# A change to a kernel

A Trainium2 kernel in raw Bass. Each change is traced through the code before it is run; then its result is given, and at the end why.

## The inputs

From the reference program:

~~~python
D_MODEL = 1024
BATCH = 1
SEQ = 512
DEPTH = 2
GRID_W = 64
CTX_LEN = 256
HEAD_DIM = 64
N_Q_HEADS = 8
N_KV_HEADS = 2
Q_GROUP = N_Q_HEADS // N_KV_HEADS
ATTN_W = N_Q_HEADS * HEAD_DIM
KV_W = N_KV_HEADS * HEAD_DIM
POOL_WINDOWS = (2, 4, 8, 16)
N_POOL_GROUPS = len(POOL_WINDOWS)
POOL_W = D_MODEL // 2
POOL_GROUP_W = POOL_W // N_POOL_GROUPS
CONV_W = D_MODEL // 2
CONV_K = 31
N_BRANCHES = 3
Q_END = ATTN_W
K_END = Q_END + KV_W
V_END = K_END + KV_W
P_END = V_END + POOL_W
C_END = P_END + 2 * CONV_W
IN_W = C_END + N_BRANCHES * D_MODEL
D_FF = -(-8 * D_MODEL // (3 * 256)) * 256
Q_BLOCK = 128
ROPE_THETA = 10000.0
EPS = 1e-6
kernel_name = 'hybrid_gqa_pool_conformer_prefix_dit'
_drawn_inputs = setup_inputs
def setup_inputs(seed: int = 0) -> dict:
    key = jax.random.key(seed)
    ks = jax.random.split(key, 32)
    f32 = jnp.float32
    D = D_MODEL
    def nrm(k, shape, scale):
        return jax.random.normal(k, shape, f32) * scale
    return {
        'x': nrm(ks[0], (BATCH, SEQ, D), 1.0),
        'c': nrm(ks[1], (BATCH, D), 1.0),
        'ctx': nrm(ks[2], (BATCH, CTX_LEN, D), 1.0),
        'c_ctx': nrm(ks[3], (D,), 1.0),
        'w_ada': nrm(ks[4], (DEPTH, D, 6 * D), 0.5 * D ** -0.5),
        'b_ada': nrm(ks[5], (DEPTH, 6 * D), 0.01),
        'g_pre1': 1.0 + nrm(ks[6], (DEPTH, D), 0.05),
        'g_post1': 1.0 + nrm(ks[7], (DEPTH, D), 0.05),
        'g_pre2': 1.0 + nrm(ks[8], (DEPTH, D), 0.05),
        'g_post2': 1.0 + nrm(ks[9], (DEPTH, D), 0.05),
        'w_in': nrm(ks[10], (DEPTH, D, IN_W), D ** -0.5),
        'q_norm': 1.0 + nrm(ks[11], (DEPTH, HEAD_DIM), 0.05),
        'k_norm': 1.0 + nrm(ks[12], (DEPTH, HEAD_DIM), 0.05),
        'w_attn_o': nrm(ks[13], (DEPTH, ATTN_W, D), ATTN_W ** -0.5),
        'pool_w': nrm(ks[14], (DEPTH, N_POOL_GROUPS, POOL_GROUP_W, POOL_GROUP_W), POOL_GROUP_W ** -0.5),
        'pool_scale': 1.0 + nrm(ks[15], (DEPTH, POOL_W), 0.05),
        'w_pool_o': nrm(ks[16], (DEPTH, POOL_W, D), POOL_W ** -0.5),
        'conv_dw': nrm(ks[17], (DEPTH, CONV_K, CONV_W), CONV_K ** -0.5),
        'conv_b': nrm(ks[18], (DEPTH, CONV_W), 0.01),
        'conv_ln_g': 1.0 + nrm(ks[19], (DEPTH, CONV_W), 0.05),
        'conv_ln_b': nrm(ks[20], (DEPTH, CONV_W), 0.01),
        'w_conv_o': nrm(ks[21], (DEPTH, CONV_W, D), CONV_W ** -0.5),
        'w_out': nrm(ks[22], (DEPTH, D, D), D ** -0.5),
        'w_ffn_in': nrm(ks[23], (DEPTH, D, 2 * D_FF), D ** -0.5),
        'w_ffn_out': nrm(ks[24], (DEPTH, D_FF, D), D_FF ** -0.5),
    }
def setup_inputs(seed=0):
    import zlib
    import numpy as np
    out = dict(_drawn_inputs(seed))
    spreads = {}
    factors = {'ctx': 4.27,
     'b_ada': 2.752,
     'g_post1': 2.727,
     'g_post2': 2.798,
     'q_norm': 8.0,
     'k_norm': 8.0,
     'pool_scale': 3.311,
     'conv_b': 8.0,
     'conv_ln_g': 4.166,
     'conv_ln_b': 28.013}
    for name, (base, spread) in spreads.items():
        noise = np.random.default_rng([zlib.crc32(name.encode()), seed]).standard_normal(out[name].shape)
        drawn = base * np.exp(spread * noise) if base else spread * noise
        out[name] = __import__('jax').numpy.asarray(drawn.astype(out[name].dtype))
    for name, factor in factors.items():
        out[name] = (out[name] * factor).astype(out[name].dtype)
    return out
~~~

## The kernel

This version passes the check below. Parts that the changes do not touch are left out, as marked.

~~~python
from contextlib import ExitStack
import numpy as np
import concourse.bass as bass
from concourse import mybir
F32 = mybir.dt.float32
F32R = mybir.dt.float32r
ACT = mybir.ActivationFunctionType
ALU = mybir.AluOpType
AX = mybir.AxisListType
P = 128
D = 1024
KT = D // P
CTX, LAT = 256, 512
T = CTX + LAT
LAYERS = 2
HD = 64
HEADS = 8
KV = 2
EPS = 1e-6
BR = 4
# ... lines 21 to 23 left out
D_FF = 2816
FT = D_FF // P
GROUPS = (8, 8, 6)
# ... lines 27 to 33 stand in the diff
    FF_IN.append(_s)
# ... lines 35 to 50 stand in the diff
V_QN, V_KN, V_PS, V_DW = 80, 81, 82, 86
V_CB = V_DW + BR * TAPS
V_LG, V_LB = V_CB + BR, V_CB + 2 * BR
# ... lines 54 to 56 left out
TT = T // P
# ... lines 58 to 60 left out
GC, GL = HALF, HALF + CTX + HALF
GW = GL + LAT + HALF
CW = GW - 2 * HALF
# ... lines 64 to 73 stand in the diff
    return 8
def build(nc, io, known):
    noted = {}
    class Tally:
        def __init__(self, name):
            self.name, self.sem, self.n = name, ctx.enter_context(nc.semaphore(name)), 0
            tallies[name] = self
        def up(self, *name):
            self.n += 1
            if name:
                assert name not in noted, name
                noted[name] = (self.name, self.n)
            return self.sem, 1
        def ago(self, back=0):
            return self.sem, max(self.n - back, 1)
    tallies = {}
    def seen(*name):
        if name not in known:
            assert not known, name
            return tallies["rounded"].sem, 1
        tally, value = known[name]
        return tallies[tally].sem, value
    ctx = ExitStack()
    with ctx:
# ... lines 98 to 107 left out
        x, pt0h, pt0l, cg, cacc, ct, ml = overlay(
            "region_x", 4 * BR * (GW + CW) + 32,
            [("x", [KT, T], F32)],
            [("pt0h", [6, LAT], F32R), ("pt0l", [6, LAT], F32R)],
            [("conv_in", [BR, GW], F32), ("conv_acc", [BR, CW], F32)],
            [("conv_norm", [BR, T], F32)],
            [("merged_l", [KT, T], F32R)])
        pt1h, pt1l, acc, ada_first = overlay(
            "region_acc", 4 * KT * T,
            [("pt1h", [6, LAT], F32R), ("pt1l", [6, LAT], F32R)],
            [("acc", [KT, T], F32)],
            [("ada_first", [ADA_SLOTS, KT * P], F32)])
# ... lines 120 to 134 left out
        hh, hl, y_tmp = overlay(
            "region_h", 2 * half,
            [("h_h", [KT, T], F32R), ("h_l", [KT, T], F32R)],
            [("y_tmp", [6, T], F32)])
        gsq, xgy, gsq_sum, xgy_sum = y_tmp[:, 0:2], y_tmp[:, 2:4], y_tmp[:, 4], y_tmp[:, 5]
# ... lines 140 to 142 left out
        t1, t2, t3 = (sb(n, [800]) for n in ("t1", "t2", "t3"))
# ... lines 144 to 148 left out
        gain = sb("gain", [LAYERS, 4, KT, 2])
# ... lines 150 to 154 left out
        A = [psf[:, 0:1024], psf[:, 1024:2048]]
        B = psf[:, 2048:3072]
        O = psf[:, 3072:3584]
        DD = psf[:, 3584:4096]
        OD, ODs = psf[:, 3072:4096], (O, DD)
# ... lines 160 to 172 left out
        x_loaded = [sem(f"x_loaded{k}") for k in range(KT)]
        rounded, split, used = Tally("rounded"), sem("split"), sem("used")
        ada_sum = Tally("ada_sum")
        ada_dot = Tally("ada_dot")
        pe_done = Tally("pe_done")
        act_tmp = Tally("act_tmp")
        act_hi = Tally("act_hi")
        act_out = Tally("act_out")
        dve_tmp = Tally("dve_tmp")
# ... lines 182 to 187 left out
        def chunks(lo):
            return ([(0, CTX, 1)] if lo == 0 else []) + [(CTX, T, 0)]
        def at(w, c0, c1):
            return w[:, 256 + c0:256 + c1]
# ... lines 192 to 227 left out
        def key_rows(ap, unit):
            h, q0, nk, q, nq, b = unit
# ... lines 230 to 236 stand in the diff
            return ns[:, (0, 1, 4, 5)[k % 4]]
        def norm_tile(n):
# ... lines 239 to 277 left out
        def _(pool):
# ... lines 279 to 289 left out
            def x_times(ly, st, lo, j):
                x_old = xm if st == "post1" else x
                if st == "post1":
                    pool.wait_ge(x_loaded[j], 16 * (ly + 2))
                pool.wait_ge(*seen("gy", ly, st, j))
                if j >= 2:
                    pool.wait_ge(*seen("vadd", ly, st, j - 2))
                out = xgy[:, j % 2, lo:T] if j else xgy_sum[:, lo:T]
                nc.gpsimd.tensor_tensor(out, x_old[:, j, lo:T], acc[:, j, lo:T], ALU.mult).then_inc(
                    *pool_norm.up("xgy", ly, st, j))
            def add_x(ly, st, lo, k):
                x_old = xm if st == "post1" else x
                if st == "post1":
                    pool.wait_ge(x_loaded[k], 16 * (ly + 2))
                pool.wait_ge(*seen("rt", ly, st, k))
                nc.gpsimd.tensor_tensor(x[:, k, lo:T], x_old[:, k, lo:T], acc[:, k, lo:T], ALU.add).then_inc(
                    *pool_norm.up("x", ly, st, k))
# ... lines 307 to 318 left out
            for ly in range(LAYERS):
                lo = lo_of(ly)
                for j in range(KT):
# ... lines 322 to 329 stand in the diff
                    for j in range(KT):
# ... lines 331 to 340 stand in the diff
                    split_run(at_s, LAYERS * SLABS)
                    for k in pool_last:
                        add_x(ly, "post2", lo, k)
        @block.tensor
        def _(pe):
            last_use = {}
            def take(w, *name):
# ... lines 348 to 354 stand in the diff
                    pe.wait_ge(split, s + 1)
# ... lines 356 to 361 stand in the diff
                                    at(out, c0, c1), w[:, s % RING, b * P:(b + 1) * P], m[:, kt, c0:c1],
                                    start=(kt == 0 and n == 0), stop=(kt == n_k - 1 and n == 2))
                        kt += 1
                    ins.then_inc(used, 1)
            def gemm_pair(outs, slabs, k_ready, cols):
                n_k, kt = sum(nb for _, _, nb in slabs), 0
# ... lines 368 to 392 left out
                    ins = nc.tensor.matmul(at(B if w == "B" else OD, c0, c1), mat, src(c0, c1), start=True, stop=True)
                ins.then_inc(*pe_done.up(*name))
            def token_sums(src, lo, kind, start=True, stop=True):
                for t in range(lo // P, TT):
                    first, last = t == lo // P, t == TT - 1
                    ins = nc.tensor.matmul(token_sum(kind, TOK[kind] + t, 1), src[:, t * P:(t + 1) * P], ones[:, 0:1],
                                           start=start and first, stop=stop and last)
                return ins
# ... lines 401 to 406 left out
            def spread(lo, kind, *name, heads=1, w="B"):
# ... lines 408 to 413 left out
                        ins = nc.tensor.matmul(at(B if w == "B" else OD, t * P, (t + 1) * P)[h * rows:(h + 1) * rows],
                                               token_rs[:, c:c + 1].to_broadcast([P, rows]), ident,
                                               start=True, stop=True)
                ins.then_inc(*pe_done.up("spread", *name))
            def square_sum(ly, st, lo, k):
                pe.wait_ge(*seen("sq2", ly, st, k))
                ins = token_sums(square(k), lo, st, start=(k == 0), stop=(k == KT - 2))
                ins.then_inc(*pe_done.up("sqsum", ly, st, k))
                noted[("stat", ly, st)] = noted[("sqsum", ly, st, k)]
# ... lines 423 to 437 stand in the diff
                shift_tile(k)
                shift_tile(k + 1)
                square_sum(0, "pre1", 0, k)
            pe.wait_ge(*seen("free", "ada", 0, 0))
            for ly in range(LAYERS):
                s0 = ly * SLABS
                lo = lo_of(ly)
                cols, full = chunks(lo), chunks(0)
# ... lines 446 to 534 left out
                for j in range(1, BR):
                    s = s0 + S_CONV + 2 * j
                    take(0, "cgate", ly, j)
                    gemm(A[0], [(s, 8)], hh, hl, cols)
# ... lines 539 to 561 stand in the diff
                    if j == 4:
                        pe.wait_ge(*seen("cqsum", ly))
# ... lines 564 to 576 stand in the diff
                    for f in range(f0, f0 + nf):
                        s = s0 + FF_IN[g] + 2 * (f - f0)
# ... lines 579 to 586 left out
                        gemm(A[1], [(s + 1, 8)], hh, hl, cols)
                    s = s0 + FF_OUT[g]
# ... lines 589 to 595 stand in the diff
        def _(act):
            nxt = [0]
# ... lines 598 to 608 left out
            def result_of(s):
                rounds(s + RING - 1)
                act.wait_ge(used, s + 1)
# ... lines 612 to 622 left out
            def h_high(ly, st, lo, shift, store=False):
                late, tile = lows_of(ly, st), norm_tile if (ly, st) == (0, "pre1") else scaled_tile
                for k in range(KT):
# ... lines 626 to 635 left out
                    if k in late:
                        act.wait_ge(*act_tmp.ago())
                        ins = nc.scalar.activation(hh[:, k, lo:T], t[:, lo:T], ACT.Copy)
                    ins.then_inc(*act_hi.up("hh", ly, st, k))
            def y_squares(ly, st, lo, j, src, scale):
                if j >= 2:
# ... lines 642 to 660 stand in the diff
                ins.then_inc(*act_tmp.up("gy", ly, st, j))
            act.dma_start(cvec[:], io["c"]).then_inc(const_loaded, 16)
            act.dma_start(vec[:], io["vec"]).then_inc(const_loaded, 16)
            act.dma_start(const[:], io["const"]).then_inc(const_loaded, 16)
            for k in range(KT):
                act.dma_start(x[:, k, :], io["x"][:, k, :]).then_inc(x_loaded[k], 16)
            act.wait_ge(const_loaded, 16 * 3)
            nc.scalar.activation(silu_c[:], cvec[:], ACT.Tanh, scale=0.5).then_inc(*act_tmp.up("ctanh"))
# ... lines 669 to 672 left out
            for ly in range(LAYERS):
                s0 = ly * SLABS
                lo = lo_of(ly)
                cols, full = chunks(lo), chunks(0)
# ... lines 677 to 769 left out
                def branch(b):
                    for j in range(KT):
                        s = s0 + (S_P0, S_P2)[b // 2] + 2 * j
                        result_of(s)
                        if j >= 2:
                            act.wait_ge(*seen("free", "value", ly, b, j - 2))
                        tt = (t1, t3)[j % 2]
                        nc.scalar.activation(tt[:, lo:T], at(A[0], lo, T), ACT.Tanh, scale=0.5).then_inc(
                            *act_out.up("free", "gate", ly, b, j))
                        rounds(s + RING)
                        if b == 2:
                            act.wait_ge(*seen("macc", ly, j))
                            nc.scalar.activation(mh[:, j, lo:T], acc[:, j, lo:T], ACT.Copy).then_inc(
# ... lines 783 to 790 stand in the diff
                            u0 = UC if s else UL
# ... lines 792 to 798 stand in the diff
                            u0 = UC if s else UL
                            ins = nc.scalar.activation(dh[:, c0:c1], d[:, u0:u0 + c1 - c0], ACT.Copy)
                        ins.then_inc(*act_hi.up("dh", ly, g))
                    else:
                        nc.scalar.activation(yph[:, g, lo:T], at(A[1], lo, T), ACT.Copy,
                                             scale=vec[:, ly, V_PS + g:V_PS + g + 1]).then_inc(
                            *act_hi.up("yph", ly, g))
                def ln_y():
                    act.wait_ge(*seen("taps", ly))
                    for j in range(BR):
                        for c0, c1, s in cols:
                            src = 0 if s or ly else GL - GC
# ... lines 811 to 821 left out
                def ln_act(j):
# ... lines 823 to 825 left out
                    nc.scalar.activation(ct[:, j, lo:T], ct[:, j, lo:T], ACT.Identity,
                                         scale=vec[:, ly, V_LG + j:V_LG + j + 1],
                                         bias=vec[:, ly, V_LB + j:V_LB + j + 1]).then_inc(*act_tmp.up())
                    act.wait_ge(*act_tmp.ago())
                    nc.scalar.activation(cacc[:, 2 + j % 2, lo:T], ct[:, j, lo:T], ACT.Tanh,
                                         scale=0.5).then_inc(*act_tmp.up("cth", ly, j))
                    act.wait_ge(*seen("cm", ly, j))
# ... lines 833 to 845 stand in the diff
                        ln_sq()
                    elif j == 3:
# ... lines 848 to 852 left out
                act.wait_ge(used, s0 + S_OUT)
                for k in range(KT):
                    act.dma_start(xm[:, k, lo:T], (io["x"] if ly == 0 else io["xs"])[:, k, lo:T]).then_inc(
                        x_loaded[k], 16)
                for j in range(KT):
                    result_of(s0 + S_OUT + j)
                    if j == 0:
                        act.wait_ge(*seen("ml", ly, KT - 1))
# ... lines 861 to 868 stand in the diff
                f0 = 0
                for g, nf in enumerate(GROUPS):
                    for f in range(f0, f0 + nf):
# ... lines 872 to 875 left out
                        nc.scalar.activation(t1[:, lo:T], at(A[0], lo, T), ACT.Tanh, scale=0.5).then_inc(
# ... lines 877 to 882 left out
                    for j in range(KT):
                        result_of(s0 + FF_OUT[g] + j)
                        if g == 0:
                            nc.scalar.activation(acc[:, j, lo:T], at(A[j % 2], lo, T), ACT.Copy).then_inc(
                                *act_out.up("free", "ffo", ly, g, j))
# ... lines 888 to 896 stand in the diff
                    for k in range(KT):
                        act.wait_ge(*seen("x", ly, "post2", k))
# ... lines 899 to 901 left out
        def _(dve):
            v = nc.vector
            def link(ins, tally, *name):
                ins.then_inc(*tally.up(*name))
                dve.wait_ge(*tally.ago())
            def variance(kind, first, cols, n, *name):
                dve.wait_ge(*seen("stat", *name))
                c = TOK[kind] + first
                buf = token_rs[:, c:c + cols]
                link(v.tensor_scalar(buf, token_sum(kind, c, cols), 1.0 / n, EPS, ALU.mult, ALU.add), dve_tmp)
                link(v.reciprocal(buf, buf), dve_tmp, "var", *name)
# ... lines 913 to 934 left out
            def y_add(ly, st, lo, j):
                dve.wait_ge(*seen("ysq", ly, st, j))
                if j:
                    v.tensor_tensor(t3[:, lo:T], t3[:, lo:T], (t1, t2)[j % 2][:, lo:T], ALU.add).then_inc(
                        *dve_tmp.up("yadd", ly, st, j))
# ... lines 940 to 947 stand in the diff
                    noted[("vadd", ly, st, 0)] = noted[("xgy", ly, st, 0)]
# ... lines 949 to 963 stand in the diff
                    dve.wait_ge(*seen("gy", ly, st, KT - 1))
                v.tensor_tensor(acc[:, k, lo:T], acc[:, k, lo:T], at(B, lo, T), ALU.mult).then_inc(
# ... lines 966 to 978 stand in the diff
                dve.wait_ge(*seen("stat", *nxt))
                r = token_rs[:, TOK[st] + t0:TOK[st] + TT]
                old, new = x_sq[:, 0, t0:TT], x_sq[:, 1, t0:TT]
                link(v.tensor_tensor(new, token_sum("gsq", TOK["gsq"] + t0, n), r, ALU.mult), dve_tmp)
                link(v.scalar_tensor_tensor(out=new, in0=token_sum("xgy", TOK["xgy"] + t0, n), scalar=2.0, in1=new,
                                            op0=ALU.mult, op1=ALU.add), dve_tmp)
                link(v.tensor_tensor(new, new, r, ALU.mult), dve_tmp)
                link(v.tensor_tensor(old, old, new, ALU.add), dve_tmp)
# ... lines 987 to 1006 stand in the diff
                    for c0, c1, s in chunks(lo):
                        ins = v.scalar_tensor_tensor(
                            out=scaled_tile(k)[:, c0:c1], in0=x[:, k, c0:c1],
# ... lines 1010 to 1019 stand in the diff
            def last_residual(ly, st, lo):
                for k in range(KT):
                    post_scale(ly, st, lo, k)
                    if k not in pool_last:
                        dve.wait_ge(*dve_tmp.ago())
                        v.tensor_tensor(x[:, k, lo:T], x[:, k, lo:T], acc[:, k, lo:T], ALU.add).then_inc(
                            *dve_tmp.up("x", ly, st, k))
            def modulation(ly, g):
                m = mod[:, ly, 8 * g:8 * g + 8, :]
                b = vec[:, ly, V_BADA + 8 * g:V_BADA + 8 * g + 8]
                first = ly == 0 and g == 0
                if first:
                    dve.wait_ge(*seen("ada", 8 * g + 7))
                src = DD[:, 0:16].rearrange("p (t s) -> p t s", s=2) if first else m
# ... lines 1034 to 1056 left out
            def ada_step(*step):
                if step not in ADA_STEPS:
                    return
                for k in (ADA_STEPS[step][0], ADA_STEPS[step][0] + 1):
                    dve.wait_ge(ada_loaded[k % 2], 16 * ((k - ADA_START) // 2 + 1))
                    ada_dots(k, ada_raw[:, k % 2, :], OD)
                    if k % KT == KT - 1:
                        modulation(k // ADA, k % ADA // KT)
# ... lines 1065 to 1084 left out
            for ly in range(LAYERS):
# ... lines 1086 to 1171 left out
                def tap(j, t, shift):
                    w = vec[:, ly, V_DW + j * TAPS + t:V_DW + j * TAPS + t + 1]
                    src = cg[:, j, shift + a0:shift + CW]
# ... lines 1175 to 1177 left out
                for j in range(BR):
# ... lines 1179 to 1189 left out
                    dve.wait_ge(*dve_out.ago())
                    link(v.tensor_scalar(taps_of(ly, j), cg[:, j, a0:CW], vec[:, ly, V_DW + j * TAPS:V_DW + j * TAPS + 1],
                                         None, ALU.mult), dve_tap)
                    for t in range(1, FIRST):
# ... lines 1194 to 1200 stand in the diff
                                               op0=ALU.add, op1=ALU.mult).then_inc(*dve_out.up(*name))
                        return
                    link(v.scalar_tensor_tensor(out=t2[:, lo:T], in0=tt[:, lo:T], scalar=1.0, in1=at(A[1], lo, T),
# ... lines 1204 to 1210 left out
                for i in range(KT):
                    merge(0, i)
                    for t in range(3 - i % 2):
                        for j in range(BR):
                            dve.wait_ge(*dve_tap.ago(BR - 1))
                            shift = i // 2 * 5 + FIRST + 3 * (i % 2) + t
                            tap(j, shift, shift).then_inc(*dve_tap.up())
                dve.wait_ge(*dve_tap.ago())
                dve.wait_ge(*dve_out.ago())
                link(v.memset(t1[:, UC + CTX:UL], 0.0), dve_tmp, "taps", ly)
                if lo == 0:
# ... lines 1222 to 1228 stand in the diff
                                               scalar=vec[:, ly, V_PS + g:V_PS + g + 1], in1=yph[:, g, lo:T],
                                               op0=ALU.mult, op1=ALU.subtract).then_inc(
# ... lines 1231 to 1235 left out
                    src, e = t2, 1
                    for m in range(g):
# ... lines 1238 to 1242 left out
                        src = dst
# ... lines 1244 to 1292 left out
                for j in range(KT):
# ... lines 1294 to 1302 left out
                    elif j == 4:
                        ln_scale()
# ... lines 1305 to 1310 stand in the diff
                for j in range(KT):
# ... lines 1312 to 1318 stand in the diff
                    for f in range(f0, f0 + nf):
                        s = s0 + FF_IN[g] + 2 * (f - f0)
# ... lines 1321 to 1324 left out
                        dve.wait_ge(used, s + 2)
# ... lines 1326 to 1329 left out
                        v.tensor_tensor(midl[:, f - f0, lo:T], t3[:, lo:T], midh[:, f - f0, lo:T],
                                        ALU.subtract).then_inc(*dve_lo.up("midl", ly, f))
                        dve.wait_ge(*dve_lo.ago())
                        ada_step(ly, f"ffin{g}", f - f0)
                    f0 += nf
                    for j in range(KT):
                        if g:
                            dve.wait_ge(used, s0 + FF_OUT[g] + j + 1)
                            link(v.tensor_tensor(acc[:, j, lo:T], acc[:, j, lo:T], at(A[j % 2], lo, T), ALU.add),
                                 dve_out, "free", "ffo", ly, g, j)
                        if g < 2:
                            ada_step(ly, f"ffo{g}", j)
                        elif j:
                            y_add(ly, "post2", lo, j - 1)
# ... lines 1344 to 1352 stand in the diff
def program(nc, scratch, io):
    known = build(scratch[0], scratch[1], {})
    build(nc, io, known)
def slabs_of(l, w_in, w_attn_o, pool_w, w_pool_o, w_conv_o, w_out, w_ffn_in, w_ffn_out, out):
    q_end, v_end = HEADS * HD, HEADS * HD + 2 * KV * HD
    p_end = v_end + BR * P
    g_end = p_end + 2 * BR * P
    def put(s, w, cols, k0=0, k1=KT):
        n = k1 - k0
        out[s, :, 0:n * P] = w[k0 * P:k1 * P, cols:cols + P].reshape(n, P, P).transpose(1, 0, 2).reshape(P, n * P)
    for n, c in ((S_KV, q_end), (S_KV + 1, q_end + KV * HD)):
        put(n, w_in, c, 0, 4)
        put(n + 2, w_in, c, 4, 8)
    for j in range(BR):
# ... lines 1367 to 1381 stand in the diff
    for g, nf in enumerate(GROUPS):
        for f in range(nf):
# ... lines 1384 to 1456 left out
~~~

## The check

Each version is built for the chip and then run in the instruction-level simulator with its race detector on. The run must end, and the outputs must be finite and agree with the reference within bounds. A version can fail by a data race, a semaphore race, a deadlock, NaN or inf, wrong values, a read of memory that it has not written, or a refusal by the build. The simulator fills memory that was never written with NaN and refuses most reads of bytes that still belong to an earlier tile. The race detector takes semaphore waits and drains, with what follows from them, as order. Queue order serves between TensorE's matmuls and transposes, except in the row-tile case below; on another engine it does not order a compute instruction's write after an earlier compute instruction's read, whatever the distance. It also counts as data races, when nothing orders them, two engines on one PSUM bank and 32-partition quadrant, reads included; two matmuls from different row tiles of one tiling mode into one bank and quadrant; and two Pool instructions in which different Q7 cores both read or both write the same 16 partitions, the cores being counted from each operand's start partition. A wait on an engine's compute instruction covers its earlier compute instructions. Most reads of SBUF or PSUM bytes last written under another tensor's name are refused, padding included.

## Change 1, to the kernel above

~~~diff
--- before.py
+++ after.py
@@ -27,7 +27,7 @@
 RING = 4
 RAW = 2
 ADA = 48
-S_KV, S_Q, S_CONV, S_P0, S_POOL, S_P1, S_P2, S_OUT, S_FF = 0, 4, 8, 16, 32, 40, 56, 72, 80
+S_KV, S_Q, S_CONV, S_P0, S_POOL, S_P2, S_OUT, S_FF = 0, 4, 8, 16, 32, 56, 72, 80
 FF_IN, FF_OUT = [], []
 _s = S_FF
 for _n in GROUPS:
@@ -35,16 +35,19 @@
     FF_OUT.append(_s + 2 * _n)
     _s += 2 * _n + KT
 SLABS = _s
-POOL_ORDER = (("u", 3), ("u", 2), ("w", 3), ("u", 1), ("w", 2), ("u", 0), ("w", 1), ("w", 0))
+POOL_ORDER = (("u", 3), ("u", 2), ("w", 3), ("u", 1), ("w", 2), ("u", 0), ("w", 1), ("gate", 0), ("w", 0))
+POOL_ORDER += tuple(step for _j in range(KT - 1) for step in (("gate", _j + 1), ("value", _j))) + (("value", KT - 1),)
+S_STEP = {step: S_POOL + _n for _n, step in enumerate(POOL_ORDER)}
+POOL_BLOCKS = {"u": 8, "w": 1, "gate": 8, "value": 4}
 ADA_PE, ADA_START = KT, 2 * KT
 ADA_SLOTS = 6
 ADA_STEPS = {}
 for _phase, _slabs in (
-        ("p2", [S_P2 + 2 * _j for _j in range(KT)]), ("out", [S_OUT + _j for _j in range(4)]),
+        ("p1", {_j: S_STEP["gate", _j] for _j in (0, 3, 4, 7)}), ("p2", [S_P2 + 2 * _j for _j in range(KT)]),
         ("ffin0", [FF_IN[0] + 2 * _j for _j in range(GROUPS[0])]), ("ffo0", [FF_OUT[0] + _j for _j in range(6)]),
         ("ffin1", [FF_IN[1] + 2 * _j for _j in range(GROUPS[1])]),
         ("ffin2", [FF_IN[2] + 2 * _j for _j in range(GROUPS[2])])):
-    for _j, _slab in enumerate(_slabs):
+    for _j, _slab in (_slabs.items() if _phase == "p1" else enumerate(_slabs)):
         ADA_STEPS[(0, _phase, _j)] = (ADA_START + 2 * len(ADA_STEPS), _slab)
 assert ADA_START + 2 * len(ADA_STEPS) == LAYERS * ADA
 V_BADA, V_GPRE1, V_GPOST1, V_GPRE2, V_GPOST2 = 0, 48, 56, 64, 72
@@ -64,10 +67,10 @@
 UC, UL = 8, 8 + CTX + 8
 UW = UL + LAT + 8
 def slab_blocks(s):
-    if S_P0 <= s < S_POOL or S_P1 <= s < S_OUT:
+    if S_P0 <= s < S_POOL or S_P2 <= s < S_OUT:
         return 4 if s % 2 else 8
-    if S_POOL <= s < S_P1:
-        return 1 if POOL_ORDER[s - S_POOL][0] == "w" else 8
+    if S_POOL <= s < S_P2:
+        return POOL_BLOCKS[POOL_ORDER[s - S_POOL][0]]
     for g, n in enumerate(GROUPS):
         if FF_OUT[g] <= s < FF_OUT[g] + KT:
             return n
@@ -230,7 +233,7 @@
             n = q_tiles(unit) * P
             out = ap[:, 0:nk // P, q * n:(q + 1) * n]
             return out if n == P else out.rearrange("p k (r q) -> p k r q", q=P)
-        pool_lows, pool_lows_late, pool_last = (1, 3, 5), (5, 6, 7), (0, 2, 4, 6)
+        pool_lows, pool_lows_late, pool_last, pool_adds = (1, 3, 5), (5, 6, 7), (0, 2, 4, 6), (1, 2, 4, 5, 6)
         def lows_of(ly, st):
             return pool_lows if (ly, st) == (0, "pre1") else pool_lows_late
         def square(k):
@@ -322,8 +325,9 @@
                     stop = ly * SLABS + S_OUT + j + RING
                     split_run(at_s, stop)
                     at_s = stop
-                    x_times(ly, "post1", lo, j)
-                for k in range(0, KT, 2):
+                    if j < KT - 1:
+                        x_times(ly, "post1", lo, j)
+                for k in pool_adds:
                     add_x(ly, "post1", lo, k)
                 lows(ly, "pre2", lo)
                 if ly == 0:
@@ -331,10 +335,11 @@
                         stop = FF_OUT[2] + j + RING
                         split_run(at_s, stop)
                         at_s = stop
-                        x_times(ly, "post2", lo, j)
+                        if j < KT - 1:
+                            x_times(ly, "post2", lo, j)
                     split_run(at_s, SLABS + RING)
                     at_s = SLABS + RING
-                    for k in range(0, KT, 2):
+                    for k in pool_adds:
                         add_x(ly, "post2", lo, k)
                     lows(1, "pre1", 0)
                 else:
@@ -348,7 +353,7 @@
                 if w in last_use:
                     pe.wait_ge(*seen("free", *last_use[w]))
                 last_use[w] = name
-            def gemm(out, slabs, xh, xl, cols, k_ready=None):
+            def gemm(out, slabs, xh, xl, cols, k_ready=None, between=None):
                 kt = 0
                 n_k = sum(nb for _, nb in slabs)
                 for s, nb in slabs:
@@ -356,6 +361,8 @@
                     for b in range(nb):
                         if k_ready is not None:
                             pe.wait_ge(*k_ready(kt))
+                        if between is not None:
+                            between(kt)
                         for n, (w, m) in enumerate(((wh, xh), (wh, xl), (wl, xh))):
                             for c0, c1, _ in cols:
                                 ins = nc.tensor.matmul(
@@ -423,15 +430,26 @@
             def t_cols(t):
                 return lambda c0, c1: t[:, c0:c1]
             def renorm(ly, st, lo, nxt):
-                pe.wait_ge(*seen("ysum", ly, st))
-                token_sums(t3, lo, st).then_inc(*pe_done.up("stat", ly, st))
+                pe.wait_ge(*seen("ysq", ly, st, KT - 1))
+                token_sums(t2, lo, st, start=False).then_inc(*pe_done.up("stat", ly, st))
+                if nxt:
+                    pe.wait_ge(*seen("xgy", ly, st, KT - 1))
+                    token_sums(xgy[:, 1], lo, "xgy", start=False, stop=False)
+                    pe.wait_ge(*seen("gsq", ly, st, KT - 1))
+                    token_sums(gsq[:, 1], lo, "gsq", start=False).then_inc(*pe_done.up("stat", *nxt))
                 spread(lo, st, ly, st)
                 if nxt:
-                    pe.wait_ge(*seen("usum", ly, st))
-                    token_sums(gsq_sum, lo, "gsq")
-                    pe.wait_ge(*seen("vsum", ly, st))
-                    token_sums(xgy_sum, lo, "xgy").then_inc(*pe_done.up("stat", *nxt))
                     spread(lo, nxt[1], *nxt, w="OD")
+            def early_sums(ly, st, lo, nxt, first):
+                def between(kt):
+                    if kt == first:
+                        pe.wait_ge(*seen("uadd" if nxt else "yadd", ly, st, KT - 2))
+                        token_sums(t3, lo, st, stop=False)
+                    elif kt == first + 1 and nxt:
+                        pe.wait_ge(*seen("vadd", ly, st, KT - 2))
+                        token_sums(gsq_sum, lo, "gsq", stop=False)
+                        token_sums(xgy_sum, lo, "xgy", start=False, stop=False)
+                return between
             pe.wait_ge(const_loaded, 16 * 3)
             pe.wait_ge(*seen("silu"))
             for k in range(0, KT, 2):
@@ -539,23 +557,28 @@
                     take(1, "cval", ly, j)
                     gemm(A[1], [(s + 1, 8)], hh, hl, cols)
                 def branch(b, xh, xl, j, ready=None):
-                    s = s0 + (S_P0, S_P1, S_P2)[b] + 2 * j
+                    s = s0 + (S_P0, None, S_P2)[b] + 2 * j
                     take(0, "gate", ly, b, j)
                     gemm(A[0], [(s, 8)], hh, hl, cols)
                     take(1, "value", ly, b, j)
                     gemm(A[1], [(s + 1, 4)], xh, xl, cols, None if j else ready)
+                def pool_gate(j):
+                    take(0, "gate", ly, 1, j)
+                    gemm(A[0], [(s0 + S_STEP["gate", j], 8)], hh, hl, cols)
+                def pool_product(g):
+                    take(1, "pout", ly, g)
+                    gemm(A[1], [(s0 + S_STEP["w", g], 1)], dh[:].rearrange("p (a t) -> p a t", a=1),
+                         dl[:].rearrange("p (a t) -> p a t", a=1), cols, k_ready=lambda k: seen("dl", ly, g))
                 for j in range(KT):
                     branch(0, oh, ol, j, lambda k: seen("ol", ly, k))
-                for n, (kind, g) in enumerate(POOL_ORDER):
-                    s = s0 + S_POOL + n
+                for kind, g in POOL_ORDER[:7]:
                     if kind == "u":
                         take(0, "pin", ly, g)
-                        gemm(A[0], [(s, 8)], hh, hl, cols)
+                        gemm(A[0], [(s0 + S_STEP["u", g], 8)], hh, hl, cols)
                     else:
-                        take(1, "pout", ly, g)
-                        gemm(A[1], [(s, 1)], dh[:].rearrange("p (a t) -> p a t", a=1),
-                             dl[:].rearrange("p (a t) -> p a t", a=1), cols,
-                             k_ready=lambda k: seen("dl", ly, g))
+                        pool_product(g)
+                pool_gate(0)
+                pool_product(0)
                 for j in range(KT):
                     if j == 2:
                         sums(ones, lambda c0, c1: cacc[:, 0, c0:c1], cols, ("cysum", ly), "cmu", ly)
@@ -564,13 +587,18 @@
                         token_sums(cacc[:, 0, :], lo, "conv").then_inc(*pe_done.up("stat", ly, "conv"))
                     if j == 5:
                         spread(lo, "conv", ly, "conv")
-                    branch(1, yph, ypl, j, lambda k: seen("ypl", ly, k))
+                    if j + 1 < KT:
+                        pool_gate(j + 1)
+                    take(1, "value", ly, 1, j)
+                    gemm(A[1], [(s0 + S_STEP["value", j], 4)], yph, ypl, cols,
+                         None if j else lambda k: seen("ypl", ly, k))
                 for j in range(KT):
                     branch(2, ych, ycl, j, lambda k: seen("ycl", ly, k))
                 for j in range(KT):
                     take(j % 2, "out", ly, j)
                     gemm(A[j % 2], [(s0 + S_OUT + j, 8)], mh, ml, cols,
-                         k_ready=(lambda k: seen("ml", ly, k)) if j == 0 else None)
+                         k_ready=(lambda k: seen("ml", ly, k)) if j == 0 else None,
+                         between=early_sums(ly, "post1", lo, True, 6) if j == KT - 1 else None)
                 renorm(ly, "post1", lo, (ly, "pre2"))
                 f0 = 0
                 for g, nf in enumerate(GROUPS):
@@ -589,7 +617,8 @@
                     for j in range(KT):
                         take(j % 2, "ffo", ly, g, j)
                         gemm(A[j % 2], [(s + j, nf)], midh, midl, cols,
-                             k_ready=(lambda k: seen("midl", ly, f0 + k)) if j == 0 else None)
+                             k_ready=(lambda k: seen("midl", ly, f0 + k)) if j == 0 else None,
+                             between=early_sums(ly, "post2", lo, ly == 0, 4) if g == 2 and j == KT - 1 else None)
                     f0 += nf
                 renorm(ly, "post2", lo, (1, "pre1") if ly == 0 else None)
         @block.scalar
@@ -642,19 +671,15 @@
                     act.wait_ge(*seen("yadd", ly, st, j - 2))
                 nc.scalar.activation((t1, t2)[j % 2][:, lo:T] if j else t3[:, lo:T], src, ACT.Square,
                                      scale=scale).then_inc(*act_tmp.up("ysq", ly, st, j))
-            def y_gain_squares(ly, st, lo, j, src, which):
+            def y_gain_squares(ly, st, lo, j):
                 if j >= 2:
                     act.wait_ge(*seen("uadd", ly, st, j - 2))
-                out = gsq[:, j % 2] if j else gsq_sum
-                for c0, c1, s in chunks(lo):
-                    ins = nc.scalar.activation(out[:, c0:c1], src[:, c0 - lo:c1 - lo], ACT.Square,
-                                               scale=gain[:, ly, which, j, s:s + 1])
-                ins.then_inc(*act_out.up("gsq", ly, st, j))
+                act.wait_ge(*seen("gy", ly, st, j))
+                nc.scalar.activation(gsq[:, j % 2, lo:T] if j else at(B, lo, T), acc[:, j, lo:T],
+                                     ACT.Square).then_inc(*act_out.up("gsq", ly, st, j))
             def y_gained(ly, st, lo, j, src, which):
                 if st == "post2":
                     act.wait_ge(*seen("ysq", ly, st, j))
-                    if ly == 0:
-                        act.wait_ge(*seen("gsq", ly, st, j))
                 for c0, c1, s in chunks(lo):
                     ins = nc.scalar.activation(acc[:, j, c0:c1], src[:, c0 - lo:c1 - lo], ACT.Copy,
                                                scale=gain[:, ly, which, j, s:s + 1])
@@ -783,8 +808,19 @@
                                 *act_hi.up("mh", ly, j))
                 act.wait_ge(*seen("free", "cval", ly, BR - 1))
                 branch(0)
-                for n, (kind, g) in enumerate(POOL_ORDER):
-                    result_of(s0 + S_POOL + n)
+                def pool_tanh(j):
+                    result_of(s0 + S_STEP["gate", j])
+                    if j < 2:
+                        act.wait_ge(*seen("dl", ly, 0))
+                    else:
+                        act.wait_ge(*seen("free", "value", ly, 1, j - 2))
+                    nc.scalar.activation((t1, t3)[j % 2][:, lo:T], at(A[0], lo, T), ACT.Tanh, scale=0.5).then_inc(
+                        *act_out.up("free", "gate", ly, 1, j))
+                for kind, g in POOL_ORDER[:9]:
+                    if kind == "gate":
+                        pool_tanh(0)
+                        continue
+                    result_of(s0 + S_STEP[kind, g])
                     if kind == "u":
                         act.wait_ge(*(seen("dev", ly, g + 1) if g < BR - 1 else seen("pads", ly)))
                         for c0, c1, s in cols:
@@ -792,7 +828,7 @@
                             ins = nc.scalar.activation(t1[:, u0:u0 + c1 - c0], at(A[0], c0, c1), ACT.Copy)
                         ins.then_inc(*act_out.up("free", "pin", ly, g))
                         if g < BR - 1:
-                            act.wait_ge(used, s0 + S_POOL + POOL_ORDER.index(("w", g + 1)) + 1)
+                            act.wait_ge(used, s0 + S_STEP["w", g + 1] + 1)
                         act.wait_ge(*seen("dev", ly, g))
                         d = (t3, t2)[g % 2]
                         for c0, c1, s in cols:
@@ -833,13 +869,9 @@
                     nc.scalar.activation(ych[:, j, lo:T], ct[:, j, lo:T], ACT.Copy, scale=0.5).then_inc(
                         *act_hi.up("ych", ly, j))
                 for j in range(KT):
-                    result_of(s0 + S_P1 + 2 * j)
-                    if j >= 2:
-                        act.wait_ge(*seen("free", "value", ly, 1, j - 2))
-                    tt = (t1, t3)[j % 2]
-                    nc.scalar.activation(tt[:, lo:T], at(A[0], lo, T), ACT.Tanh, scale=0.5).then_inc(
-                        *act_out.up("free", "gate", ly, 1, j))
-                    result_of(s0 + S_P1 + 2 * j + 1)
+                    if j + 1 < KT:
+                        pool_tanh(j + 1)
+                    result_of(s0 + S_STEP["value", j])
                     if j == 0:
                         ln_y()
                     elif j == 2:
@@ -861,8 +893,8 @@
                     y = at(A[j % 2], lo, T)
                     y_squares(ly, "post1", lo, j, y, 0.5)
                     y_gained(ly, "post1", lo, j, y, 1)
-                    y_gain_squares(ly, "post1", lo, j, y, 1)
-                    noted[("free", "out", ly, j)] = noted[("gsq", ly, "post1", j)]
+                    noted[("free", "out", ly, j)] = noted[("gy", ly, "post1", j)]
+                    y_gain_squares(ly, "post1", lo, j)
                 root("post1", TT, ly, "post1")
                 root("pre2", TT, ly, "pre2")
                 h_high(ly, "pre2", lo, 3 * KT)
@@ -888,9 +920,9 @@
                         elif g == 2:
                             act.wait_ge(*seen("free", "ffo", ly, g, j))
                             y_squares(ly, "post2", lo, j, acc[:, j, lo:T], 1.0)
+                            y_gained(ly, "post2", lo, j, acc[:, j, lo:T], 3)
                             if ly == 0:
-                                y_gain_squares(ly, "post2", lo, j, acc[:, j, lo:T], 3)
-                            y_gained(ly, "post2", lo, j, acc[:, j, lo:T], 3)
+                                y_gain_squares(ly, "post2", lo, j)
                 rounds(s0 + SLABS + RING - 1)
                 root("post2", TT, ly, "post2")
                 if ly:
@@ -940,8 +972,6 @@
                     dve.wait_ge(*dve_tmp.ago())
                 else:
                     noted[("yadd", ly, st, 0)] = noted[("ysq", ly, st, 0)]
-                if j == KT - 1:
-                    noted[("ysum", ly, st)] = noted[("yadd", ly, st, j)]
             def gain_adds(ly, st, lo, j):
                 if j == 0:
                     noted[("uadd", ly, st, 0)] = noted[("gsq", ly, st, 0)]
@@ -949,15 +979,20 @@
                     return
                 dve.wait_ge(*seen("gsq", ly, st, j))
                 dve.wait_ge(*seen("gsq", ly, st, 0))
-                link(v.tensor_tensor(gsq_sum[:, lo:T], gsq_sum[:, lo:T], gsq[:, j % 2, lo:T], ALU.add), dve_tmp,
-                     "uadd", ly, st, j)
+                out = gsq_sum[:, lo:T] if j == KT - 2 else at(B, lo, T)
+                link(v.tensor_tensor(out, at(B, lo, T), gsq[:, j % 2, lo:T], ALU.add), dve_tmp, "uadd", ly, st, j)
                 dve.wait_ge(*seen("xgy", ly, st, j))
                 dve.wait_ge(*seen("xgy", ly, st, 0))
-                link(v.tensor_tensor(xgy_sum[:, lo:T], xgy_sum[:, lo:T], xgy[:, j % 2, lo:T], ALU.add), dve_tmp,
-                     "vadd", ly, st, j)
-                if j == KT - 1:
-                    noted[("usum", ly, st)] = noted[("uadd", ly, st, j)]
-                    noted[("vsum", ly, st)] = noted[("vadd", ly, st, j)]
+                old = xgy_sum[:, lo:T] if j == 1 else at(OD, lo, T)
+                out = xgy_sum[:, lo:T] if j == KT - 2 else at(OD, lo, T)
+                link(v.tensor_tensor(out, old, xgy[:, j % 2, lo:T], ALU.add), dve_tmp, "vadd", ly, st, j)
+            def last_product(ly, st, lo):
+                x_old = xm if st == "post1" else x
+                if st == "post1":
+                    dve.wait_ge(x_loaded[KT - 1], 16 * (ly + 2))
+                dve.wait_ge(*seen("gy", ly, st, KT - 1))
+                v.tensor_tensor(xgy[:, 1, lo:T], x_old[:, KT - 1, lo:T], acc[:, KT - 1, lo:T], ALU.mult).then_inc(
+                    *dve_tmp.up("xgy", ly, st, KT - 1))
             def post_scale(ly, st, lo, k):
                 if k == 0:
                     dve.wait_ge(*seen("spread", ly, st))
@@ -966,13 +1001,6 @@
                     *dve_tmp.up("rt", ly, st, k))
                 if k == KT - 1:
                     noted[("free", "spread", ly, st)] = noted[("rt", ly, st, k)]
-            def add_x(ly, st, lo, k):
-                dve.wait_ge(*seen("rt", ly, st, k))
-                if st == "post1":
-                    dve.wait_ge(x_loaded[k], 16 * (ly + 2))
-                x_old = xm if st == "post1" else x
-                v.tensor_tensor(x[:, k, lo:T], x_old[:, k, lo:T], acc[:, k, lo:T], ALU.add).then_inc(
-                    *dve_tmp.up("x", ly, st, k))
             def next_variance(ly, st, lo, nxt):
                 t0 = lo // P
                 n = TT - t0
@@ -987,20 +1015,15 @@
                 buf = token_rs[:, TOK[nxt[1]] + t0:TOK[nxt[1]] + TT]
                 link(v.tensor_scalar(buf, old, 1.0 / D, EPS, ALU.mult, ALU.add), dve_tmp)
                 link(v.reciprocal(buf, buf), dve_tmp, "var", *nxt)
+            def add_x(ly, st, lo, k):
+                x_old = xm if st == "post1" else x
+                if st == "post1":
+                    dve.wait_ge(x_loaded[k], 16 * (ly + 2))
+                dve.wait_ge(*dve_tmp.ago())
+                v.tensor_tensor(x[:, k, lo:T], x_old[:, k, lo:T], acc[:, k, lo:T], ALU.add).then_inc(
+                    *dve_tmp.up("x", ly, st, k))
             def renorm(ly, st, lo, nxt, which, shift):
-                y_add(ly, st, lo, KT - 1)
-                variance(st, lo // P, (T - lo) // P, D, ly, st)
-                gain_adds(ly, st, lo, KT - 1)
-                for k in range(3):
-                    post_scale(ly, st, lo, k)
-                add_x(ly, st, lo, 1)
-                dve.wait_ge(*seen("rs", ly, st))
-                next_variance(ly, st, lo, nxt)
-                for k in range(3, 5):
-                    post_scale(ly, st, lo, k)
-                add_x(ly, st, lo, 3)
-                dve.wait_ge(*seen("spread", *nxt))
-                for k in range(KT):
+                def scaled(k):
                     dve.wait_ge(*seen("x", ly, st, k))
                     if k == KT - 1:
                         dve.wait_ge(*seen("hl", *nxt, 0))
@@ -1010,10 +1033,20 @@
                             scalar=gain[:, nxt[0], which, k, s:s + 1], in1=at(OD, c0, c1),
                             op0=ALU.mult, op1=ALU.mult)
                         ins.then_inc(*(dve_tmp.up("t", *nxt, k) if s == 0 else dve_tmp.up()))
-                    if k + 5 < KT:
-                        post_scale(ly, st, lo, k + 5)
-                        if k != 1:
-                            add_x(ly, st, lo, k + 5)
+                variance(st, lo // P, (T - lo) // P, D, ly, st)
+                dve.wait_ge(*seen("rs", ly, st))
+                next_variance(ly, st, lo, nxt)
+                post_scale(ly, st, lo, 0)
+                add_x(ly, st, lo, 0)
+                for k in (1, 2):
+                    post_scale(ly, st, lo, k)
+                dve.wait_ge(*seen("spread", *nxt))
+                for k in range(KT):
+                    scaled(k)
+                    if k + 3 < KT:
+                        post_scale(ly, st, lo, k + 3)
+                        if k + 3 not in pool_adds:
+                            add_x(ly, st, lo, k + 3)
                     if k and k - 1 not in pool_lows_late:
                         low(*nxt, lo, shift, scaled_tile, k - 1)
                 noted[("free", "spread", *nxt)] = noted[("t", *nxt, KT - 1)]
@@ -1194,7 +1227,7 @@
                         link(tap(j, t, t), dve_tap)
                 def merge(b, j):
                     dve.wait_ge(*seen("free", "gate", ly, b, j))
-                    dve.wait_ge(used, s0 + (S_P0, S_P1, S_P2)[b] + 2 * j + 2)
+                    dve.wait_ge(used, s0 + (S_STEP["value", j] + 1 if b == 1 else (S_P0, None, S_P2)[b] + 2 * j + 2))
                     tt, dst, name = (t1, t3)[j % 2], acc[:, j, lo:T], ("free", "value", ly, b, j)
                     if b == 0:
                         v.scalar_tensor_tensor(out=dst, in0=tt[:, lo:T], scalar=1.0, in1=at(A[1], lo, T),
@@ -1222,7 +1255,9 @@
                     v.memset(t1[:, 0:UC], 0.0).then_inc(*dve_tmp.up())
                 link(v.memset(t1[:, UL + LAT:UW], 0.0), dve_tmp, "pads", ly)
                 b0 = 0 if lo == 0 else UL - 8
-                for n, (kind, g) in enumerate(POOL_ORDER):
+                for kind, g in POOL_ORDER[:9]:
+                    if kind == "gate":
+                        continue
                     if kind == "w":
                         dve.wait_ge(*seen("yph", ly, g))
                         v.scalar_tensor_tensor(out=ypl[:, g, lo:T], in0=at(A[1], lo, T),
@@ -1305,6 +1340,7 @@
                     elif j < 7:
                         ln_silu(2 * (j - 5))
                         ln_silu(2 * (j - 5) + 1)
+                    ada_step(ly, "p1", j)
                 for j in range(KT):
                     merge(2, j)
                     ada_step(ly, "p2", j)
@@ -1312,7 +1348,7 @@
                     if j:
                         y_add(ly, "post1", lo, j - 1)
                         gain_adds(ly, "post1", lo, j - 1)
-                    ada_step(ly, "out", j)
+                last_product(ly, "post1", lo)
                 renorm(ly, "post1", lo, (ly, "pre2"), 2, 3 * KT)
                 f0 = 0
                 for g, nf in enumerate(GROUPS):
@@ -1344,9 +1380,9 @@
                             if ly == 0:
                                 gain_adds(ly, "post2", lo, j - 1)
                 if ly == 0:
+                    last_product(ly, "post2", lo)
                     renorm(ly, "post2", lo, (1, "pre1"), 0, 0)
                 else:
-                    y_add(ly, "post2", lo, KT - 1)
                     variance("post2", lo // P, (T - lo) // P, D, ly, "post2")
                     last_residual(ly, "post2", lo)
     return noted
@@ -1367,15 +1403,16 @@
         put(S_Q + j, w_in, j * P)
         put(S_CONV + 2 * j, w_in, p_end + (BR + j) * P)
         put(S_CONV + 2 * j + 1, w_in, p_end + j * P)
-    for n, (kind, g) in enumerate(POOL_ORDER):
-        if kind == "u":
-            put(S_POOL + n, w_in, v_end + g * P)
-        else:
-            out[S_POOL + n, :, 0:P] = pool_w[g]
-    for b, (s, w) in enumerate(((S_P0, w_attn_o), (S_P1, w_pool_o), (S_P2, w_conv_o))):
-        for j in range(KT):
-            put(s + 2 * j, w_in, g_end + b * D + j * P)
-            put(s + 2 * j + 1, w, j * P, 0, BR)
+    for g in range(BR):
+        put(S_STEP["u", g], w_in, v_end + g * P)
+        out[S_STEP["w", g], :, 0:P] = pool_w[g]
+    for j in range(KT):
+        put(S_P0 + 2 * j, w_in, g_end + j * P)
+        put(S_P0 + 2 * j + 1, w_attn_o, j * P, 0, BR)
+        put(S_STEP["gate", j], w_in, g_end + D + j * P)
+        put(S_STEP["value", j], w_pool_o, j * P, 0, BR)
+        put(S_P2 + 2 * j, w_in, g_end + 2 * D + j * P)
+        put(S_P2 + 2 * j + 1, w_conv_o, j * P, 0, BR)
     for j in range(KT):
         put(S_OUT + j, w_out, j * P)
     f0 = 0
~~~

### Trace

1. The diff, hunk by hunk.
- Constants: `S_P1` goes. `POOL_ORDER` grows by gate/value steps. `S_STEP`, `POOL_BLOCKS` and the "p1" entries of `ADA_STEPS` are new, and "out" entries are gone.
- `slab_blocks`: block counts from `POOL_BLOCKS`. `pool_adds` is new.
- Pool: `x_times` for j = 7 is dropped in both post stages; `add_x` runs over `pool_adds`.
- PE: `gemm` gains `between`; `renorm` sums the last tile from `t2`, `xgy[:, 1]`, `gsq[:, 1]`; `early_sums` is called inside the last "out" gemm and the last "ffo" gemm.
- PE: pool phase is reordered (`pool_gate`, `pool_product`).
- ACT: `y_gain_squares` squares `acc`, with tile 0 into `at(B, lo, T)`; `pool_tanh` runs one step ahead; "free out" becomes "gy".
- DVE: `gain_adds` accumulates in B and OD; `last_product`; `renorm` reordered; `merge` waits by `S_STEP`; `ada_step` moves from "out" to "p1".
- Host: `slabs_of` packs by `S_STEP`.

2. Slab numbering. Nine entries plus 7·2 plus 1 gives 24, and `S_POOL` 32 + 24 = 56 = `S_P2`. `S_P2` is even, so `return 4 if s % 2 else 8` still holds there. PE uses u3,u2,w3,u1,w2,u0,w1 (`POOL_ORDER[:7]`), then gate 0, w 0, then gate j+1, value j, which is index order, so `used` after slab s is s + 1. The ADA steps number 4+8+8+6+8+6 = 40, and 16 + 80 = 96 = `LAYERS * ADA`. Closed. By the end of p2, 12 steps reach k = 39, the same point as the former p2 plus out.

3. Does `pool_tanh` overwrite a live tile? Gate 0 writes `t1`, gate 1 writes `t3`; `t1` holds the u0 data and `t3` is `d` for g = 0. Both wait `seen("dl", ly, 0)`, after DVE has consumed them. For j ≥ 2 it waits `("free", "value", ly, 1, j - 2)`, the merge that read the same tile. The merge waits on `S_STEP["value", j] + 1`. Closed.

4. Can the pool phase wait on itself? Before value j, PE issues gate j+1, whose `take(0, ...)` needs tanh j. ACT issues tanh j+1 and then waits for value j, whose `take(1, ...)` needs merge j−1. Merge j−1 itself waits for tanh j−1 and value j−1 only. At j = 4 PE waits `cqsum`; ACT has by then gates 4 and value 3, enough to complete its j = 2 trip, which holds `ln_sq`. No cycle shows in the printed lines; the bodies of the ln steps are left out.

5. The sums in PSUM. ACT writes B at j = 0; DVE's `gain_adds(1)` reads B and `gsq[:, 1]`, one PSUM input and one SBUF input, which the Trainium skill's PSUM page allows VectorE. It waits `gsq` 0. `gain_adds(6)` moves the result to `gsq_sum` in SBUF, so TensorE reads SBUF. For xgy, j = 1 reads `xgy_sum` and writes OD, j = 2..5 stay in OD, j = 6 returns to `xgy_sum`. Each partial has a writer before its reader. The banks behind `token_sum` are left out, so whether `start=False` on xgy and the open group for `st` are safe cannot be decided from the lines.

6. Does `post_scale` overwrite `acc` while ACT squares it? PE's `renorm` waits `gsq` 7 before `spread`, and DVE waits `spread` before its first `post_scale`. Pool's reads are covered by the `xgy` waits. Closed for stages with `nxt`.

7. `add_x` ownership: Pool does 1,2,4,5,6; DVE does 0 explicitly and, through `if k + 3 not in pool_adds`, 3 and 7. All eight "x" names are noted once. `xgy` 7 is noted by `last_product` only. Closed.

8. `early_sums` in the "out" phase. At j = 7, kt = 6, PE waits `uadd` 6; at kt = 7, `vadd` 6. Does DVE need slab out 7 to produce them? Its loop is `if j: y_add(..., j - 1); gain_adds(..., j - 1)`. `y_add(6)` waits `ysq` 6, from ACT's j = 6 trip. `gain_adds(6)` waits `gsq` 6, also from that trip, and `xgy` 6 from Pool. Pool's trip 6 splits up to `S_OUT + 6 + RING` exclusive, slab `S_OUT + 9`, which ACT rounds in `result_of` of out 6. None of these needs out 7 to finish. The out phase proceeds.

9. `early_sums` in the "ffo" phase, g = 2. `GROUPS[2]` is 6, so the gemm for j = 7 has kt 0..5, one slab `(s + j, nf)`. At kt = 4, `between(4)` runs `pe.wait_ge(*seen("uadd" if nxt else "yadd", ly, st, KT - 2))`. For ly = 0 that is `uadd` 6 of post2. The slab's `ins.then_inc(used, 1)` stands after all six kt.

10. Who produces `uadd` 6 here? `gain_adds(ly, "post2", lo, j - 1)` with j = 7, under `elif j:`. The same DVE trip begins, because g = 2 is true, with
`dve.wait_ge(used, s0 + FF_OUT[g] + j + 1)`,
that is `used ≥ FF_OUT[2] + 8` for ly = 0. By step 2, slab FF_OUT[2] + 7, the j = 7 gemm, supplies that count on its completion. So DVE reaches `y_add(6)` and `gain_adds(6)` only after the j = 7 gemm ends.

11. Could another place note `uadd` 6 earlier? Trip j = 6 calls `y_add(5)` and `gain_adds(5)`; only j = 0 is noted from elsewhere (`noted[("uadd", ly, st, 0)]`). The call after the loop is `last_product` and `renorm`, later still. Could the named wait be met by a smaller value? `seen` returns the exact count taken by the link of that add on `dve_tmp`, and `dve_tmp` is raised by DVE in program order, so its earlier instructions cannot reach it. In the first building pass `known` is empty, but its result is only used for names; the second build carries the real value.

12. Could `used` get the missing count elsewhere? It is raised once per slab in the gemms, and PE is stopped inside that slab. Its remaining instructions are behind the wait on the same queue. So PE waits for DVE and DVE for PE, in layer 0. Layer 1 has the same shape through `yadd` 6, as `y_add(6)` also sits in trip j = 7 behind the `used` wait.

13. The remaining hunk, `slabs_of`, writes gate j from `g_end + D + j * P` and value j from `w_pool_o` with four blocks, matching `POOL_BLOCKS`; consistent.

14. Weighing. The cycle of steps 9 to 12 holds on every schedule. The undecided bank placement in step 5 could matter as a race or wrong value, and nothing printed shows one. The forecast is that the kernel gets through layer 0 up to the last "ffo" gemm of group 2 and stops there, with TensorE waiting for `uadd` 6 and VectorE for `used`.

Verdict before the run: it deadlocks (chance of passing: 3 in 100).

### Result

The version deadlocked.

~~~text
DeadlockException: Deadlock detected!
simulate(): machine quiescent with 53 timeline(s) still parked — deadlock:
  core 0 I-1216: parked on SemWait { wait: SyncWait { sync_type: semaphore, id: 122, ant_name: Some("rounded"), wait_mode: sem_ge_imm, wait_value: Some(152), wait_reg: None }, receive_overhead_ns: 35 }
  core 0 I-15056: parked on SemWait { wait: SyncWait { sync_type: semaphore, id: 124, ant_name: Some("used"), wait_mode: sem_ge_imm, wait_value: Some(148), wait_reg: None }, receive_overhead_ns: 4 }
  core 0 I-18314: parked on SemWait { wait: SyncWait { sync_type: semaphore, id: 124, ant_name: Some("used"), wait_mode: sem_ge_imm, wait_value: Some(148), wait_reg: None }, receive_overhead_ns: 7 }
[cut]
~~~

## Trying a fix

Steps 9 to 12 found this. `FF_OUT[2]` is 140, so both parked waits for `used` 148 match trip 7, VectorE's among them. The `rounded` 152 wait belongs to a left-out line, likely a follower. The adds must precede VectorE's `used` wait.

~~~diff
--- before.py
+++ after.py
@@ -1370,4 +1370,8 @@
                     f0 += nf
                     for j in range(KT):
+                        if g == 2 and j:
+                            y_add(ly, "post2", lo, j - 1)
+                            if ly == 0:
+                                gain_adds(ly, "post2", lo, j - 1)
                         if g:
                             dve.wait_ge(used, s0 + FF_OUT[g] + j + 1)
@@ -1376,8 +1380,4 @@
                         if g < 2:
                             ada_step(ly, f"ffo{g}", j)
-                        elif j:
-                            y_add(ly, "post2", lo, j - 1)
-                            if ly == 0:
-                                gain_adds(ly, "post2", lo, j - 1)
                 if ly == 0:
                     last_product(ly, "post2", lo)
~~~

The adds for tile 6 now need only trip 6 of ScalarE and Pool, which rest on slabs up to 146, so `uadd`, `vadd` and layer 1's `yadd` arrive while slab 147 is open. Tile data and counts stay the same. The last add that reads OD may now overlap the early token sums of `t3`, as in the out phase; the left-out bank placement behind `token_sum` could still hide a race or a cleared partial sum. Chance of passing: 73 in 100.

The patched version passed the check.

The run confirms the cure in the simulator (the patched version was not run on a chip). The early sums stay, and no wait is added. Given up is an overlap: in all seven trips from `j` = 1 the `acc` add of tile `j` now follows the adds of tile `j - 1`, though the cycle needed this in trip 7 alone. "rest on slabs up to 146" holds for finished gemms; Pool's trip 6 also splits slabs up to 149. That VectorE is among the parked waits is inferred from the code, and so is TensorE's wait for `uadd` 6, which the printed part of the message does not show.

## Why change 1 failed

A wait inside a gemm may need only work that can finish before that slab's `ins.then_inc(used, 1)`, which stands after the last `kt`. This follows from the code's own semaphores. Before the change TensorE waited for the sums only in `renorm`, after that increment. A chip would hang too: the waits are real semaphore waits, and the Trainium skill's page on debugging hangs lists unsatisfiable waits as a cause.

The trace in hindsight. The forecast was right. Steps 9 to 12 decided it; steps 9, 10 and 12 hold.

Step 11 has one false phrase: "its result is only used for names". The first build's result also carries counts: `noted[name] = (self.name, self.n)`, read back by `tally, value = known[name]`. The conclusion there does not depend on it.

Steps 3, 4 and 8 rest partly on left-out lines (the deviation and norm bodies, `rounds`, `split_run`). Step 5 left the token-sum banks open. The patched version keeps those lines and passed, so for the simulator both that doubt and the reordered pool phase are settled.

To carry over. When a wait is moved inside a gemm, ahead of its completion increment, find the instruction that produces the awaited value and check that no wait it depends on, in its own loop trip or earlier, on its own engine or another, needs that same gemm to finish.
